# A change to a kernel

A Trainium2 kernel in Tile. Each change is traced through the code before it is run; then its result is given, and at the end why.

## The inputs

From the reference program:

~~~python
D_MODEL = 1024
BATCH = 1
SEQ = 512
DEPTH = 2
GRID_W = 64
CTX_LEN = 256
MLA_HEADS = 4
MLA_Q_RANK = 256
MLA_KV_RANK = 128
MLA_NOPE = 128
MLA_ROPE = 64
MLA_V = 128
MLA_SCALE = (MLA_NOPE + MLA_ROPE) ** -0.5
Q_BLOCK = 128
ROPE_BASE = 10000.0
ML_HEADS = 4
ML_DH = 64
ML_W = ML_HEADS * ML_DH
ML_CHUNK = 128
LRU_W = 256
LRU_BLOCKS = 4
LRU_BD = LRU_W // LRU_BLOCKS
CONV_W = 4
CONV_LEFT = 2
LRU_C = 8.0
D_FF = 4 * D_MODEL
EPS = 1e-6
MLA_IN = MLA_Q_RANK + MLA_KV_RANK + MLA_ROPE
ML_IN = 4 * ML_W + 4 * ML_HEADS
LRU_IN = 2 * LRU_W
D_IN = MLA_IN + ML_IN + LRU_IN
MIX_W = MLA_HEADS * MLA_V + ML_W + LRU_W
kernel_name = "hymba_style_mla_mlstm_rglru_diffusion_trunk"
_drawn_inputs = setup_inputs
def setup_inputs(seed: int = 0) -> dict:
    key = jax.random.key(seed)
    ks = jax.random.split(key, 24)
    L = DEPTH
    nrm = lambda k, shape, s: jax.random.normal(k, shape, jnp.float32) * s
    gk = jax.random.split(ks[11], 4)
    f_bias = jnp.linspace(3.0, 6.0, ML_HEADS, dtype=jnp.float32)
    ml_gate_bias = jnp.concatenate([
        nrm(gk[0], (L, ML_HEADS), 0.1),
        f_bias + nrm(gk[1], (L, ML_HEADS), 0.1),
        nrm(gk[2], (L, ML_HEADS), 0.1),
        f_bias + nrm(gk[3], (L, ML_HEADS), 0.1)], axis=-1)
    a0 = jax.random.uniform(ks[18], (L, 2, LRU_W), jnp.float32, minval=0.9, maxval=0.999)
    return {
        "x": nrm(ks[0], (BATCH, SEQ, D_MODEL), 1.0),
        "c": nrm(ks[1], (BATCH, D_MODEL), 1.0),
        "ctx": nrm(ks[2], (BATCH, CTX_LEN, D_MODEL), 1.0),
        "c_ctx": nrm(ks[3], (D_MODEL,), 1.0),
        "w_mod": nrm(ks[4], (L, D_MODEL, 6 * D_MODEL), 0.5 * D_MODEL ** -0.5),
        "b_mod": nrm(ks[5], (L, 6 * D_MODEL), 0.02),
        "w_in": nrm(ks[6], (L, D_MODEL, D_IN), D_MODEL ** -0.5),
        "mla_g_q": 1.0 + nrm(ks[7], (L, MLA_Q_RANK), 0.1),
        "mla_w_uq": nrm(ks[8], (L, MLA_Q_RANK, MLA_HEADS * (MLA_NOPE + MLA_ROPE)), MLA_Q_RANK ** -0.5),
        "mla_g_kv": 1.0 + nrm(ks[9], (L, MLA_KV_RANK), 0.1),
        "mla_w_ukv": nrm(ks[10], (L, MLA_KV_RANK, MLA_HEADS * (MLA_NOPE + MLA_V)), MLA_KV_RANK ** -0.5),
        "ml_gate_bias": ml_gate_bias,
        "lru_conv_w": nrm(ks[12], (L, CONV_W, LRU_W), CONV_W ** -0.5),
        "lru_conv_b": nrm(ks[13], (L, LRU_W), 0.02),
        "lru_w_a": nrm(ks[14], (L, 2, LRU_BLOCKS, LRU_BD, LRU_BD), LRU_BD ** -0.5),
        "lru_b_a": nrm(ks[15], (L, 2, LRU_W), 0.02),
        "lru_w_x": nrm(ks[16], (L, 2, LRU_BLOCKS, LRU_BD, LRU_BD), LRU_BD ** -0.5),
        "lru_b_x": nrm(ks[17], (L, 2, LRU_W), 0.02),
        "lru_lam": jnp.log(a0) - jnp.log1p(-a0),
        "w_out": nrm(ks[19], (L, MIX_W, D_MODEL), MIX_W ** -0.5),
        "w_ff1": nrm(ks[20], (L, D_MODEL, D_FF), D_MODEL ** -0.5),
        "w_ff2": nrm(ks[21], (L, D_FF, D_MODEL), D_FF ** -0.5),
        "final_g": 1.0 + nrm(ks[22], (D_MODEL,), 0.1),
    }
def setup_inputs(seed=0):
    import zlib
    import numpy as np
    out = dict(_drawn_inputs(seed))
    spreads = {}
    factors = {'mla_g_q': 8.0, 'mla_g_kv': 6.301, 'lru_conv_b': 4.437, 'lru_b_a': 31.519, 'lru_b_x': 8.0}
    for name, (base, spread) in spreads.items():
        noise = np.random.default_rng([zlib.crc32(name.encode()), seed]).standard_normal(out[name].shape)
        drawn = base * np.exp(spread * noise) if base else spread * noise
        out[name] = __import__('jax').numpy.asarray(drawn.astype(out[name].dtype))
    for name, factor in factors.items():
        out[name] = (out[name] * factor).astype(out[name].dtype)
    return out
~~~

## The kernel

This version passes the check below. Parts that the changes do not touch are left out, as marked.

~~~python
from contextlib import ExitStack
import numpy as np
import concourse.bass as bass
import concourse.tile as tile
from concourse import mybir
from concourse._compat import with_exitstack
F32 = mybir.dt.float32
F32R = mybir.dt.float32r
I32 = mybir.dt.int32
AF = mybir.ActivationFunctionType
OP = mybir.AluOpType
AX = mybir.AxisListType
PSUM = bass.MemoryType.PSUM
L = 2
D = 1024
NK = 8
SEQ = 512
CTX = 256
T = CTX + SEQ
NB = T // 128
NF = 32
FB = 4
EPS = 1e-6
H = 4
NOPE = 128
ROPE = 64
VD = 128
QR = 256
KVR = 128
SCALE = (NOPE + ROPE) ** -0.5
DH = 64
GRID_W = 64
NEG = -1e30
COL_CONVW, COL_CONVB, COL_BA, COL_BX, COL_LAM = 0, 8, 10, 14, 18
COL_GQ, COL_GKV, COL_GB, COL_BMOD = 22, 24, 25, 26
NCOL_L = 74
COL_FG = L * NCOL_L
COL_C = COL_FG + 8
NCOLS = COL_C + 16
CST_ID, CST_COS, CST_SIN, CST_MASK = 0, 128, 128 + SEQ, 128 + 2 * SEQ
NCST = 1408
BOTH = [(0, CTX), (CTX, T)]
LAT = [(CTX, T)]
HALVES = [(CTX, CTX + SEQ // 2), (CTX + SEQ // 2, T)]
PO = 1024 - T
@with_exitstack
def trunk_kernel(ctx, tc, ins, out, dbg=None):
    nc = tc.nc
    dma = nc.sync.dma_start
    act = nc.scalar.activation
    V = nc.vector
    mm = nc.tensor.matmul
    const = ctx.enter_context(tc.tile_pool(name="const", bufs=1))
    wp = ctx.enter_context(tc.tile_pool(name="wp", bufs=3))
    sl = ctx.enter_context(tc.tile_pool(name="sl", bufs=1))
    sp = ctx.enter_context(tc.tile_pool(name="sp", bufs=2))
    pp = ctx.enter_context(tc.tile_pool(name="pp", bufs=1, space=PSUM))
    dp = ctx.enter_context(tc.tile_pool(name="dp", bufs=1, space=bass.MemoryType.DRAM))
    gdma = nc.gpsimd.dma_start
    SLOTS = {"u": 16, "z": 16, "lx": 4, "ls": 4, "aw": 3}
    SB = 3120
    def slot(tag, name, dt=F32, shape=None):
        return view(sl.tile([128, SB // 4], dt, tag=tag, bufs=SLOTS[tag], name=name), shape)
    def view(t, shape):
        if shape is None:
            return t[:, :T]
        n = int(np.prod(shape))
        names = "abcd"[:len(shape)]
        return t[:, :n].rearrange(f"p ({' '.join(names)}) -> p {' '.join(names)}",
                                  **{c: v for c, v in zip(names[1:], shape[1:])})
    def ps2(name="p2"):
        return pp.tile([128, 1024], F32, tag="p2", bufs=3, name=name)
    def ps1(name="p1"):
        return pp.tile([128, 512], F32, tag="p1", bufs=2, name=name)
    def dump(key, ap):
        if dbg is not None and key in dbg:
            dma(dbg[key], ap)
    ident = const.tile([128, 128], F32, name="ident")
    dma(ident, ins["cst"][:, CST_ID:CST_ID + 128])
    cols = const.tile([128, NCOLS], F32, name="cols")
    dma(cols, ins["cols"])
    x = [const.tile([128, T], F32, name=f"x{k}") for k in range(NK)]
    cst = const.tile([128, NCST - 128], F32, name="cst")
    cosT, sinT = cst[:, 0:SEQ], cst[:, SEQ:2 * SEQ]
    mask = cst[:, 2 * SEQ:2 * SEQ + 256].rearrange("p (d t) -> p d t", d=2)
    ones = const.tile([128, 1], F32, name="ones")
    nc.any.memset(ones, 1.0)
    fold = const.tile([128, 2], F32, name="fold")
    V.reduce_sum(fold, ident.rearrange("p (j r) -> p r j", j=4)[:, 0:2], axis=AX.X)
    def col(l, c):
        return cols[:, l * NCOL_L + c:l * NCOL_L + c + 1]
    def run(g):
        for _ in g:
            pass
    def chain(*gens):
        for g in gens:
            yield from g
    def slow(g, f):
        for c in g:
            yield f * c
    def weave(*gens):
        at = [[0.0, i, g] for i, g in enumerate(gens)]
        while any(e[2] is not filler for e in at):
            e = min(at)
            c = next(e[2], None)
            if c is None:
                at.remove(e)
            else:
                e[0] += c
                yield c
    def split_raw(src, shape):
        raw = wp.tile(shape, F32, tag="raw", bufs=3, name="raw")
        dma(raw, src)
        hi = wp.tile(shape, F32R, tag="whi", name="whi")
        lo = wp.tile(shape, F32R, tag="wlo", name="wlo")
        nc.scalar.copy(hi, raw)
        V.tensor_tensor(lo, raw, hi.bitcast(F32), op=OP.subtract)
        return hi, lo
    def split_act(src, a, b, tag, name, shape=None, tag2=None):
        hi = slot(tag, name + "h", F32R, shape)
        lo = slot(tag2 or tag, name + "l", F32R, shape)
        h, w = (hi[:, a:b], lo[:, a:b]) if shape is None else (hi, lo)
        nc.scalar.copy(h, src)
        V.tensor_tensor(w, src, h.bitcast(F32), op=OP.subtract)
        return hi, lo
    PASSES = ((0, 0), (0, 1), (1, 0))
    def mm3(dst, w, r, first, last):
        for i, (a, b) in enumerate(PASSES):
            mm(dst, w[a], r[b], start=first and i == 0, stop=last and i == 2)
    def dense(ps, wk, rk, segs, M=128):
        n = len(wk)
        for k in range(n):
            for i, (a, b) in enumerate(PASSES):
                for t0, t1 in segs:
                    mm(ps[:M, PO + t0:PO + t1], wk[k][a], rk[k][b][:, t0:t1],
                       start=(k == 0 and i == 0), stop=(k == n - 1 and i == 2))
            yield 1e-3 * (segs[-1][1] - segs[0][0]) * 1.3
    def rsqrt(v, n):
        s = sp.tile([128, 2, 24], F32, tag="rsq", bufs=2, name="rsq")
        y, t = s[:, 0, :n], s[:, 1, :n]
        V.tensor_scalar(t.bitcast(I32), v.bitcast(I32), 1, None, op0=OP.arith_shift_right)
        V.tensor_scalar(y.bitcast(I32), t.bitcast(I32), -1.0, float(0x5F1FFFF9), op0=OP.mult, op1=OP.add)
        V.tensor_tensor(t, y, y, op=OP.mult)
        V.tensor_tensor(t, t, v, op=OP.mult)
        V.tensor_scalar(t, t, -0.703952253, 0.703952253 * 2.38924456, op0=OP.mult, op1=OP.add)
        V.tensor_tensor(y, y, t, op=OP.mult)
        V.tensor_tensor(t, y, y, op=OP.mult)
        V.tensor_tensor(t, t, v, op=OP.mult)
        V.tensor_scalar(v, t, 0.375, -1.25, op0=OP.mult, op1=OP.add)
        V.tensor_tensor(t, t, v, op=OP.mult)
        V.scalar_tensor_tensor(y, t, 1.875, y, op0=OP.add, op1=OP.mult)
        return y
    class Norm:
        def __init__(self, segs, n, name):
            self.segs, self.n, self.name = segs, n, name
            self.acc = None
        def add(self, c, segs=None):
            a, e = (segs or self.segs)[0][0], (segs or self.segs)[-1][1]
            if self.acc is None:
                self.acc, self.has = slot("z", self.name + "acc"), set()
            if a not in self.has:
                self.has.add(a)
                act(self.acc[:, a:e], c[:, a:e], AF.Square)
            else:
                sq = slot("aw", self.name + "sq")
                act(sq[:, a:e], c[:, a:e], AF.Square)
                V.tensor_tensor(self.acc[:, a:e], self.acc[:, a:e], sq[:, a:e], op=OP.add)
        def columns(self, seg, out=None):
            a, e = seg
            nb = (e - a) // 128
            ps = ps1("nps")
            for i in range(nb):
                mm(ps[:, i:i + 1], self.acc[:, a + 128 * i:a + 128 * i + 128], ones, start=True, stop=True)
            v = sp.tile([128, 24], F32, tag="rsv", bufs=2, name="rsv")
            V.tensor_scalar(v[:, :nb], ps[:, :nb], 1.0 / self.n, EPS, op0=OP.mult, op1=OP.add)
            return ps, rsqrt(v[:, :nb], nb)
        def rinv(self, seg):
            ps, y = self.columns(seg)
            for i in range((seg[1] - seg[0]) // 128):
                mm(ps[:, 128 * i:128 * i + 128], y[:, i:i + 1].to_broadcast([128, 128]), ident, start=True, stop=True)
            return ps[:, :seg[1] - seg[0]]
    cs = const.tile([128, NK, 32], F32, name="cs")
    nc.any.memset(cs, 0.0)
    act(cs[:, :, 0:2], cols[:, COL_C:COL_C + 16].rearrange("p (k r) -> p k r", r=2), AF.Silu)
    modv = [const.tile([128, 6, NK, 2], F32, name=f"mod{l}") for l in range(L)]
    def mod_vec(l, v, pace):
        ps = ps1("modp")
        for k in range(NK):
            w = wp.tile([128, D], F32, tag="raw", bufs=3, name="modw")
# ... lines 190 to 195 left out
        st = sp.tile([128, 256], F32, tag="vw", bufs=2, name="modst")
# ... lines 197 to 209 left out
    def mod_load(l, v, j, tags):
        ws = []
        for i, tag in enumerate(tags):
            w = slot(tag, "modw", shape=[2, 256])
            dma(w, ins["w_mod"][l, 256 * i:256 * i + 256, v * D + 256 * j:v * D + 256 * j + 256]
                .rearrange("(k p) c -> p k c", p=128))
            ws.append(w)
        return ws
    def mod_block(l, v, j, ws):
        ps = ps1("modp")
        for k in range(NK):
            mm(ps[32 * (k % 4):32 * (k % 4) + 32, :256], cs[:, k, :], ws[k // 2][:, k % 2], start=(k < 4), stop=(k >= 4))
        st = sp.tile([128, 256], F32, tag="vw", bufs=2, name="modst")
        V.tensor_copy(st, ps[:, :256])
        pt = ps1("modt")
        b0 = l * NCOL_L + COL_BMOD + v * NK + 2 * j
        for hh in range(2):
            mm(pt[:, 2 * hh:2 * hh + 2], st[:, 128 * hh:128 * hh + 128], fold, start=True, stop=True)
        V.tensor_tensor(modv[l][:, v, 2 * j:2 * j + 2], pt[:, 0:4].rearrange("p (h r) -> p h r", r=2),
                        cols[:, b0:b0 + 2].unsqueeze(2).to_broadcast([128, 2, 2]), op=OP.add)
        if v in (1, 4):
            V.tensor_scalar(modv[l][:, v, 2 * j:2 * j + 2], modv[l][:, v, 2 * j:2 * j + 2], 1.0, None, op0=OP.add)
    def cond(seg):
        return 1 if seg[0] == 0 else 0
    def new_u():
        return [(slot("u", "uh", F32R), slot("u", "ul", F32R)) for _ in range(NK)]
    def modulated(l, v, segs, norm):
        u = new_u()
        for s in segs:
            modulate(l, v, s, norm.rinv(s), range(NK), u)
        return u
    def modulate(l, v, s, rinv, chunks, u):
        r, Q = cond(s), slice(*s)
        for k in chunks:
            xn = slot("aw", "xn")
            scale, shift = [modv[l][:, v + i, k, r:r + 1] for i in (1, 0)]
            V.scalar_tensor_tensor(xn[:, Q], x[k][:, Q], scale, rinv, op0=OP.mult, op1=OP.mult)
            hi, lo = u[k]
            act(hi[:, Q], xn[:, Q], AF.Identity, bias=shift)
            V.scalar_tensor_tensor(lo[:, Q], xn[:, Q], shift, hi[:, Q].bitcast(F32), op0=OP.add, op1=OP.subtract)
    def gated_add(l, v, m, ps, segs):
        for s in segs:
            r = cond(s)
            V.scalar_tensor_tensor(x[m][:, s[0]:s[1]], ps[:, PO + s[0]:PO + s[1]],
                                   modv[l][:, v, m, r:r + 1], x[m][:, s[0]:s[1]],
                                   op0=OP.mult, op1=OP.add)
    def wchunks(hl):
        return [(hl[0][:, k], hl[1][:, k]) for k in range(NK)]
    def out_proj(l, part, y, sweeps, norm=None):
        for segs in sweeps:
            for mp in range(NK // 2):
                w = split_raw(ins["w_outc"][l, part, mp], [128, 2, 4, 128])
                for mi in range(2):
                    m = 2 * mp + mi
                    ps = ps2("outp")
                    yield from dense(ps, [(w[0][:, mi, i], w[1][:, mi, i]) for i in range(4)], y, segs)
                    gated_add(l, 2, m, ps, segs)
                    if norm is not None:
                        norm.add(x[m], segs)
    class First:
        def __init__(self, wks, rk, Ms):
            self.wks, self.rk, self.Ms = wks, rk, Ms
            self.ps = [ps2("first") for _ in wks]
        def step(self, s, k):
            for ps, wk, M in zip(self.ps, self.wks, self.Ms):
                for i, (a, b) in enumerate(PASSES):
                    mm(ps[:M, PO + s[0]:PO + s[1]], wk[k][a][:, :M], self.rk[k][b][:, s[0]:s[1]],
                       start=(k == 0 and i == 0), stop=(k == NK - 1 and i == 2))
    def in_chunk(l, u, c, segs, got, M=128):
        w = wchunks(split_raw(ins["w_inc"][l, c], [128, NK, 128]))
        ps = ps2("inp")
        yield from dense(ps, [(a[:, :M], b[:, :M]) for a, b in w], u, segs, M)
        got(ps)
    def in_gates(l, u, z):
        z["kg"] = slot("z", "kg")
        z["spare"] = [slot("lx", "xp", shape=[SB // 4]) for _ in range(2)]
        z["xb"] = [t[:, :T + 6] for t in z["spare"]]
        for xp in z["xb"]:
            nc.any.memset(xp[:, 0:2], 0.0)
            nc.any.memset(xp[:, CTX + 2:CTX + 5], 0.0)
            nc.any.memset(xp[:, T + 5:T + 6], 0.0)
        w = [wchunks(split_raw(ins["w_inc"][l, c], [128, NK, 128])) for c in range(3)]
        first = First(w, u, [80, 128, 128])
        yield first
        act(z["kg"][:80], first.ps[0][:80, PO:], AF.Identity, bias=col(l, COL_GB)[:80])
        for xp, ps in zip(z["xb"], first.ps[1:]):
            nc.scalar.copy(xp[:, 2:2 + CTX], ps[:, PO:PO + CTX])
            nc.scalar.copy(xp[:, CTX + 5:T + 5], ps[:, PO + CTX:])
    def in_kvq(l, u, z, t0):
        z["kt"] = [slot("z", "kt", shape=[NB, 128]) for _ in range(2)]
        z["vt"] = [slot("z", "vt", shape=[NB, 2, DH + 1]) for _ in range(2)]
        for t in z["vt"]:
            nc.any.memset(t[:, :, :, DH:DH + 1], 1.0)
        for half in range(2):
            ws = [split_raw(ins["w_inkv"][l, half, i], [128, 4, 256]) for i in range(2)]
            for b in range(NB):
                ps = ps2("kvp")
                for k in range(NK):
                    w = ws[k // 4]
                    bs = slice(128 * b, 128 * b + 128)
                    mm3(ps[:, :256], (u[k][0][:, bs], u[k][1][:, bs]),
                        (w[0][:, k % 4], w[1][:, k % 4]), k == 0, k == NK - 1)
                    if k % 2:
                        yield 0.66
                for p in range(2):
                    pv = ps[:, 128 * p:128 * p + 128]
                    if half == 0:
                        nc.scalar.copy(z["kt"][p][:, b], pv)
                    else:
                        nc.scalar.copy(z["vt"][p][:, b, :, 0:DH], pv.rearrange("p (h d) -> p h d", h=2))
        z["q"] = [slot("z", "mlq") for _ in range(2)]
        for c in range(2):
            yield from in_chunk(l, u, 3 + c, BOTH if t0 == 0 else LAT,
                                lambda ps: act(z["q"][c][:, t0:], ps[:, PO + t0:], AF.Copy, scale=DH ** -0.5))
    def in_mla(l, u, z, t0):
        lat = BOTH if t0 == 0 else LAT
        z["ckv"] = slot("z", "ckv")
        def got_kv(ps):
            nc.scalar.copy(z["ckv"], ps[:, PO:])
            norm = Norm(BOTH, KVR, "ckvn")
            norm.add(z["ckv"])
            for s in BOTH:
                V.scalar_tensor_tensor(z["ckv"][:, s[0]:s[1]], z["ckv"][:, s[0]:s[1]], col(l, COL_GKV), norm.rinv(s),
                                       op0=OP.mult, op1=OP.mult)
        yield from in_chunk(l, u, 9, BOTH, got_kv)
        norm = Norm(lat, QR, "cqn")
        z["cq"] = []
        for c in range(2):
            def got(ps):
                norm.add(ps[:, PO:])
                g = col(l, COL_GQ + c)
                hi, lo = slot("z", "cqh", F32R), slot("z", "cql", F32R)
                act(hi[:, t0:], ps[:, PO + t0:], AF.Copy, scale=g)
                V.scalar_tensor_tensor(lo[:, t0:], ps[:, PO + t0:], g, hi[:, t0:].bitcast(F32),
                                       op0=OP.mult, op1=OP.subtract)
                z["cq"].append((hi, lo))
            yield from in_chunk(l, u, 10 + c, lat, got)
        qs = sp.tile([128, 2, NB], F32, tag="qsc", bufs=1, name="qsc")
        for s in lat:
            b = slice(s[0] // 128, s[1] // 128)
            _, y = norm.columns(s)
            V.tensor_scalar(qs[:, 0, b], y, SCALE, None, op0=OP.mult)
            V.tensor_scalar(qs[:, 1, b], y, -SCALE, None, op0=OP.mult)
        z["qsc"] = qs
        yield 0.5
    def in_outgates(l, u, z, t0):
        mla_keys(l, z)
        z["o"] = [slot("z", "o") for _ in range(2)]
        lat = BOTH if t0 == 0 else LAT
        for c in range(2):
            yield from in_chunk(l, u, 7 + c, lat,
                                lambda ps: act(z["o"][c][:, t0:], ps[:, PO + t0:], AF.Tanh, scale=0.5))
        for c in range(2):
            def got(ps):
                g = slot("aw", "gelu")
                act(g[:, t0:], ps[:, PO + t0:], AF.Gelu_apprx_tanh)
                V.tensor_tensor(z["gb"][c][:, t0:], z["gb"][c][:, t0:], g[:, t0:], op=OP.mult)
                dump(f"yC{c}.{l}", z["gb"][c])
            yield from in_chunk(l, u, 5 + c, lat, got)
    def lru(l, z, t0):
        wl = wp.tile([128, 2, 2, 2, 128], F32, tag="raw", bufs=3, name="lruw")
        dma(wl, ins["w_lru"][l])
        lam = cols[:, l * NCOL_L + COL_LAM:l * NCOL_L + COL_LAM + 4]
        t = sp.tile([128, 6, 4], F32, tag="lrus", bufs=1, name="lrus")
# ... lines 374 to 388 left out
        hb = sp.tile([128, 8], F32, tag="lrub", bufs=1, name="lrub")
# ... lines 390 to 392 left out
        for c in range(2):
            xp = z["xb"][c]
            xst = slot("lx", "xs", shape=[SB // 4])
            z["spare"].append(xst)
            xs = xst[:, :T]
            w = [col(l, COL_CONVW + 4 * c + j) for j in range(4)]
# ... lines 399 to 406 left out
            for d in range(2):
                for g in range(2):
# ... lines 409 to 417 left out
                    yield 1.3
            z["spare"] += [sp_[k] for k in ((0, 1), (1, 1), (0, 0), (1, 0)) if k in sp_]
            av, wv = [], []
            for d in range(2):
# ... lines 422 to 451 left out
    R = 36
    def ml_gates(l, z):
        kg = z["kg"]
        def row(tag, name, init=False):
            t = slot(tag, name)[:R]
            if init:
                nc.any.memset(t, 0.0)
            return t
# ... lines 460 to 494 left out
        w = lf
        c3 = lambda ap: ap.rearrange("p (c t) -> p c t", t=128)
        bc = lambda ap, n: ap.unsqueeze(2).to_broadcast([4, n, 128])
        for d, P in ((0, slice(0, 4)), (1, slice(32, 36))):
            end = r[P, 127:T:128] if d == 0 else r[P, 0:T:128]
# ... lines 500 to 503 left out
        P = slice(0, 4)
        V.tensor_copy(w2[P, 0:128], r[P, 0:128])
        V.tensor_tensor(c3(w2[P, 128:]), c3(r[P, 128:]), bc(m[P, 127:T - 1:128], NB - 1), op=OP.add)
        P = slice(32, 36)
# ... lines 508 to 523 left out
        wold = sp.tile([128, 2, 2, NB], F32, tag="wold", bufs=1, name="wold")
# ... lines 525 to 534 left out
        rd = dp.tile([2, 4, T], F32, name=f"r{l}")
# ... lines 536 to 539 left out
    def mlstm(l, z, t0):
        b0 = t0 // 128
        r, colt, wold = z["r"], z["colt"], z["wold"]
        def ccol(i, off, d, h, b):
            c = off + 32 * d + h
            return colt[i][:, b, c:c + 1]
        kT = []
        for c in range(2):
            pt = ps2("kTp")
            for b in range(NB):
                nc.tensor.transpose(pt[:, PO + 128 * b:PO + 128 * b + 128], z["kt"][c][:, b], ident)
            t = view(z["spare"][2 + c], None)
            nc.scalar.copy(t, pt[:, PO:])
            kT.append(t)
            yield 1.3
        order = [list(range(NB)), [1, 0, 5, 4, 3, 2]]
        C = [view(t, [2, NB, DH + 1]) for t in z["spare"][4:6]]
        for i in range(NB - 1):
            for d in range(2):
                b, nb = order[d][i], order[d][i + 1]
                vw = sp.tile([128, H, DH + 1], F32, tag="vw", bufs=2, name="vw")
# ... lines 561 to 572 left out
                    if i == 0:
                        V.tensor_copy(C[d][:, p, nb], kv)
                    else:
                        V.scalar_tensor_tensor(C[d][:, p, nb], C[d][:, p, b], wold[:, d, p, b:b + 1], kv,
                                               op0=OP.mult, op1=OP.add)
                yield 0.6
        nbl = NB - b0
        hsum = [view(t, [NB, 2, DH]) for t in z["spare"][0:2]]
        lat = BOTH if b0 == 0 else LAT
        B = slice(b0, NB)
        for h in range(H):
            p, j = h // 2, h % 2
            hp = slice(64 * j, 64 * j + 64)
            sT = ps2("sT")
            for b in range(b0, NB):
                bs = slice(128 * b, 128 * b + 128)
                mm(sT[:, PO + 128 * b:PO + 128 * b + 128], kT[p][hp, bs], z["q"][p][hp, bs], start=True, stop=True)
            yield 0.8
            for d in range(2):
                wT = slot("aw", "wT")
                gdma(wT[:, t0:], r[d, h:h + 1, t0:].to_broadcast([128, T - t0]))
                for b in range(b0, NB):
                    V.scalar_tensor_tensor(wT[:, 128 * b:128 * b + 128], wT[:, 128 * b:128 * b + 128], ccol(0, 0, d, h, b),
                                           mask[:, d], op0=OP.add, op1=OP.add)
                act(wT[:, t0:], wT[:, t0:], AF.Exp)
                yield 2.0
                V.tensor_tensor(wT[:, t0:], wT[:, t0:], sT[:, PO + t0:], op=OP.mult)
                pn = ps1("pn")
                for b in range(b0, NB):
                    mm(pn[:, 65 * b:65 * b + 65], wT[:, 128 * b:128 * b + 128], z["vt"][p][:, b, j], start=True, stop=True)
                yield 1.2
                pi = ps1("pi")
                first = order[d][0]
                for b in range(b0, NB):
                    if b != first:
                        mm(pi[:, 65 * b:65 * b + 65], z["q"][p][hp, 128 * b:128 * b + 128], C[d][hp, p, b],
                           start=True, stop=True)
                nd = sp.tile([128, NB, DH + 1], F32, tag="nd", bufs=2, name="nd")
                n3 = lambda ps, b_, e_: ps[:, 65 * b_:65 * e_].rearrange("p (b c) -> p b c", c=65)
                spans = [(b0, NB)] if first < b0 else [(a, e) for a, e in ((b0, first), (first + 1, NB)) if a < e]
                for a, e in spans:
                    V.tensor_tensor(nd[:, a:e], n3(pi, a, e),
                                    colt[1][:, a:e, 32 * d + h:32 * d + h + 1].to_broadcast([128, e - a, DH + 1]),
                                    op=OP.mult)
                    V.tensor_tensor(nd[:, a:e], nd[:, a:e], n3(pn, a, e), op=OP.add)
                if first >= b0:
                    V.tensor_copy(nd[:, first], pn[:, 65 * first:65 * first + 65])
                yield 1.2
                den = sp.tile([128, NB, 1], F32, tag="den", bufs=2, name="den")
                dcol = nd[:, B, DH:DH + 1]
                V.scalar_tensor_tensor(den[:, B], dcol, -1.0, dcol, op0=OP.mult, op1=OP.max)
                V.tensor_tensor(den[:, B], den[:, B], colt[1][:, B, 64 + 32 * d + h:65 + 32 * d + h], op=OP.max)
                V.reciprocal(den[:, B], den[:, B])
                rb = den[:, B].to_broadcast([128, nbl, DH])
                if d == 0:
                    V.tensor_tensor(hsum[p][:, B, j], nd[:, B, 0:DH], rb, op=OP.mult)
                else:
                    V.tensor_tensor(nd[:, B, 0:DH], nd[:, B, 0:DH], rb, op=OP.mult)
                    V.tensor_tensor(hsum[p][:, B, j], hsum[p][:, B, j], nd[:, B, 0:DH], op=OP.add)
                yield 0.8
        ms = sp.tile([128, 1, NB, H], F32, tag="hms", bufs=1, name="hms")
        for p in range(2):
            sq = slot("aw", "hsq", shape=[NB, 2, DH])
            act(sq[:, B], hsum[p][:, B], AF.Square)
            V.reduce_sum(ms[:, 0, B, 2 * p:2 * p + 2], sq[:, B], axis=AX.X)
        V.tensor_scalar(ms[:, 0, B], ms[:, 0, B], 4.0 / DH, 4.0 * EPS, op0=OP.mult, op1=OP.add)
        ri = rsqrt(ms[:, 0, B].rearrange("p b h -> p (b h)"), nbl * H).rearrange("p (b h) -> p b h", h=H)
        yield 1.5
        for h in range(H):
            p, j = h // 2, h % 2
            V.tensor_tensor(hsum[p][:, B, j], hsum[p][:, B, j],
                            ri[:, :, h:h + 1].to_broadcast([128, nbl, DH]), op=OP.mult)
            yield 0.4
        for c in range(2):
            pt = ps2("hT")
            for b in range(b0, NB):
                nc.tensor.transpose(pt[:, PO + 128 * b:PO + 128 * b + 128],
                                    hsum[c][:, b].rearrange("p h d -> p (h d)"), ident)
            V.scalar_tensor_tensor(z["o"][c][:, t0:], z["o"][c][:, t0:], 1.0, pt[:, PO + t0:], op0=OP.add, op1=OP.mult)
            dump(f"yB{c}.{l}", z["o"][c])
            yield 1.3
    def wsl(w, a):
        return w[0][:, a:a + 128], w[1][:, a:a + 128]
    def mla_keys(l, z):
        kr, sw = [view(t, None) for t in z["spare"][6:8]]
        kg = z["kg"]
        for g in range(2):
            gdma(kr[64 * g:64 * g + 64], kg[0:64])
        for g in range(4):
            gdma(sw[32 * g:32 * g + 32, CTX:], kg[32 * (1 - g % 2):32 * (1 - g % 2) + 32, CTX:])
        z["krsw"] = kr, sw
    def mla_queries(l, z, t0):
        lat = BOTH if t0 == 0 else LAT
        wr = split_raw(ins["w_uqr"][l], [128, 1024])
        wn = split_raw(ins["w_uqn"][l], [128, 1024])
        wuk = split_raw(ins["w_uk"][l], [128, 512])
        z["qr"], z["qk"], qn = [], [], {}
        def rotary(p):
            x0, x1 = ps2("qrp"), ps2("qrp")
            yield from dense(x0, [wsl(wr, 256 * c + 128 * p) for c in range(2)], z["cq"], lat)
            yield from dense(x1, [wsl(wr, 512 + 256 * c + 128 * p) for c in range(2)], z["cq"], LAT)
            xr, sw = slot("aw", "xr"), slot("aw", "sw")
            if t0 == 0:
                nc.scalar.copy(xr[:, :CTX], x0[:, PO:PO + CTX])
            V.tensor_tensor(sw[:, CTX:], x1[:, PO + CTX:], sinT, op=OP.mult)
            V.tensor_tensor(xr[:, CTX:], x0[:, PO + CTX:], cosT, op=OP.mult)
            V.tensor_tensor(xr[:, CTX:], xr[:, CTX:], sw[:, CTX:], op=OP.add)
            for j in range(2):
                a, b = slice(64 * j, 64 * j + 64), slice(64 - 64 * j, 128 - 64 * j)
                t = slot("u", "qr", F32R)
                nc.scalar.copy(t[a, t0:], xr[a, t0:])
                V.tensor_tensor(t[b, t0:], xr[a, t0:], t[a, t0:].bitcast(F32), op=OP.subtract)
                z["qr"].append(t)
        def nope(h):
            ps = ps2("qnp")
            yield from dense(ps, [wsl(wn, 512 * c + 128 * h) for c in range(2)], z["cq"], lat)
            qn[h] = split_act(ps[:, PO + t0:], t0, T, "u", "qn")
        def latent(h):
            ps = ps2("qkp")
            yield from dense(ps, [wsl(wuk, 128 * h)], [qn.pop(h)], lat)
            z["qk"].append(split_act(ps[:, PO + t0:], t0, T, "uuzz"[h], "qk"))
        def tokens():
            pt = ps2("ckvT")
            for b in range(NB):
                nc.tensor.transpose(pt[:, PO + 128 * b:PO + 128 * b + 128], z["ckv"][:, 128 * b:128 * b + 128], ident)
            z["ckvT"] = split_act(pt[:, PO:], 0, T, "u", "ckvT")
            z["ckvn"] = split_act(z["ckv"], 0, T, "u", "ckv")
            yield 1.0
        def keys():
            kr, sw = z["krsw"]
            V.tensor_tensor(sw[:, CTX:], sw[:, CTX:], sinT, op=OP.mult)
            V.tensor_tensor(kr[:, CTX:], kr[:, CTX:], cosT, op=OP.mult)
            V.tensor_tensor(kr[:, CTX:], kr[:, CTX:], sw[:, CTX:], op=OP.add)
            z["kr"] = split_act(kr, 0, T, "z", "krhl")
            dump(f"kr.{l}", kr)
            yield 1.0
        yield from chain(nope(0), rotary(0), latent(0), nope(1), tokens(), rotary(1), latent(1), nope(2), keys(),
                         nope(3), latent(2), latent(3))
    def attention(l, z, t0):
        lat = BOTH if t0 == 0 else LAT
        ckv, ckvT, kr = z["ckvn"], z["ckvT"], z["kr"]
        raw = wp.tile([128, 512], F32, tag="raw", bufs=3, name="raw")
        dma(raw, ins["w_uv"][l])
        wuv = split_act(raw, 0, 512, "u", "wuv")
        z["yA"] = []
        def scores(b):
            h, hp, qs, nkey = b["h"], b["hp"], b["qs"], b["nkey"]
            qb = qs.start // 128
            ks = [sg for sg in BOTH if sg[1] <= nkey]
            S = ps2("S")
            for i, (wa, ra) in enumerate(PASSES):
                for a, e in ks:
                    mm(S[:, PO + a:PO + e], z["qk"][h][wa][:, qs], ckv[ra][:, a:e], start=(i == 0), stop=False)
            for a, e in ks:
                mm(S[:, PO + a:PO + e], z["qr"][h][:, qs], kr[0][:, a:e], start=False, stop=False)
            for a, e in ks:
                mm(S[:, PO + a:PO + e], z["qr"][h][hp, qs], kr[1][hp, a:e], start=False, stop=True)
            Sv = S[:, PO:PO + nkey]
            mx = sp.tile([128, 4], F32, tag="mx", bufs=4, name="mx")
            V.reduce_max(mx[:, 0:1], Sv, axis=AX.X)
            V.tensor_tensor(mx[:, 1:2], mx[:, 0:1], z["qsc"][:, 1, qb:qb + 1], op=OP.mult)
            pr = slot("aw", "pr")
            act(pr[:, :nkey], Sv, AF.Exp, scale=z["qsc"][:, 0, qb:qb + 1], bias=mx[:, 1:2], accum_out=mx[:, 2:3])
            V.reciprocal(mx[:, 3:4], mx[:, 2:3])
            V.tensor_scalar(pr[:, :nkey], pr[:, :nkey], mx[:, 3:4], None, op0=OP.mult)
            b["pr"] = pr
        def transpose(b):
            nkb, qi, pr = b["nkey"] // 128, b["qi"], b["pr"]
            if qi == 0:
                b["g"]["pT"] = [(slot("lx", "pTh", F32R, [3, 256]), slot("ls", "pTl", F32R, [3, 256]))
                                for _ in range((nkb + 2) // 3)]
            pt = ps2("pT")
            for k in range(nkb):
                nc.tensor.transpose(pt[:, PO + 128 * k:PO + 128 * k + 128], pr[:, 128 * k:128 * k + 128], ident)
            ptv = pt[:, PO:PO + 128 * nkb].rearrange("p (b q) -> p b q", q=128)
            for i, (th, tl) in enumerate(b["g"]["pT"]):
                n = min(3, nkb - 3 * i)
                oh = th[:, :n, 128 * qi:128 * qi + 128]
                nc.scalar.copy(oh, ptv[:, 3 * i:3 * i + n])
                V.tensor_tensor(tl[:, :n, 128 * qi:128 * qi + 128], ptv[:, 3 * i:3 * i + n], oh.bitcast(F32),
                                op=OP.subtract)
        def values(b):
            g, nkb, hd = b["g"], b["nkey"] // 128, b["head"]
            if "ol" not in hd:
                hd["ol"] = (slot("u", "olh", F32R), slot("u", "oll", F32R))
            ol, g0 = hd["ol"], g["g0"]
            py = ps1("py")
            for k in range(nkb):
                pT = g["pT"][k // 3]
                mm3(py[:, :256], wsl(ckvT, 128 * k), (pT[0][:, k % 3], pT[1][:, k % 3]), k == 0, k == nkb - 1)
            nc.scalar.copy(ol[0][:, g0:g0 + 256], py[:, :256])
            V.tensor_tensor(ol[1][:, g0:g0 + 256], py[:, :256], ol[0][:, g0:g0 + 256].bitcast(F32), op=OP.subtract)
            if b["last"]:
                ps = ps2("yA")
                run(dense(ps, [wsl(wuv, VD * b["h"])], [ol], lat))
                z["yA"].append(split_act(ps[:, PO + t0:], t0, T, "zuuz"[b["h"]], "yA"))
        blocks = []
        for h in range(H):
            head = {}
            for s0, s1 in lat:
                for g0 in range(s0, s1, 256):
                    g = {"g0": g0}
                    for qi in range(2):
                        q0 = g0 + 128 * qi
                        blocks.append({"h": h, "hp": slice(64 * (h % 2), 64 * (h % 2) + 64), "qs": slice(q0, q0 + 128),
                                       "nkey": CTX if s0 == 0 else T, "g": g, "qi": qi, "head": head,
                                       "last": q0 + 128 == T})
        n = len(blocks)
        for i in range(n + 2):
            if i < n:
                scores(blocks[i])
                yield 2.0 * blocks[i]["nkey"] / T
            if 0 <= i - 1 < n:
                transpose(blocks[i - 1])
                yield 1.2 * blocks[i - 1]["nkey"] / T
            if 0 <= i - 2 < n and blocks[i - 2]["qi"] == 1:
                values(blocks[i - 2])
                yield 1.9 * blocks[i - 2]["nkey"] / T + blocks[i - 2]["last"]
    def mlp(l, segs, sweeps, u, norm):
        t0 = segs[0][0]
        flat = [s for sw in sweeps for s in sw]
        def act2(f, ps):
            t = slot("aw", "hrelu")
            act(t[:, t0:], ps[:, PO + t0:], AF.Relu)
            act(t[:, t0:], t[:, t0:], AF.Square)
            hi = slot("z", "hh", F32R)
            lo = slot("lx" if f % 2 else "ls", "hl", F32R)
            V.tensor_copy(hi[:, t0:], t[:, t0:])
            V.tensor_tensor(lo[:, t0:], t[:, t0:], hi[:, t0:].bitcast(F32), op=OP.subtract)
            return hi, lo
        def ff1(f):
            hs = []
            if f == 0:
                first = First([wchunks(split_raw(ins["w_ff1c"][l, i], [128, NK, 128])) for i in range(3)], u, [128] * 3)
                for s in flat:
                    for k in range(NK):
                        first.step(s, k)
                hs = [act2(f, ps) for ps in first.ps]
            for i in range(len(hs), FB):
                w = wchunks(split_raw(ins["w_ff1c"][l, f * FB + i], [128, NK, 128]))
                ps = ps2("ff1")
                yield from dense(ps, w, u, segs)
                hs.append(act2(f, ps))
            h[f] = hs
        def ff2(f):
            for sg in sweeps if f == NF // FB - 1 else [segs]:
                for mp in range(NK // 2):
                    w = split_raw(ins["w_ff2c"][l, f, mp], [128, 2, FB, 128])
                    for mi in range(2):
                        m = 2 * mp + mi
                        ps = ps2("ff2")
                        yield from dense(ps, [(w[0][:, mi, i], w[1][:, mi, i]) for i in range(FB)], h[f], sg)
                        gated_add(l, 5, m, ps, sg)
                        if f == NF // FB - 1:
                            norm.add(x[m], sg)
        h = {}
        yield from ff1(0)
        for f in range(1, NF // FB):
            yield from ff1(f)
            yield from ff2(f - 1)
            del h[f - 1]
        yield from ff2(NF // FB - 1)
    tags = iter(["z"] * 13 + ["ls"] * 4 + ["lx"] * 2 + ["z"] * 13)
    mod_loads = lambda j: [mod_load(0, v, j, [next(tags) for _ in range(4)]) for v in range(2)]
    modw = {0: mod_loads(0)}
    norm = Norm(BOTH, D, "n1")
    for k in range(NK):
        dma(x[k][:, :CTX], ins["ctxT"][:, k])
        dma(x[k][:, CTX:], ins["xT"][:, k])
        norm.add(x[k])
    modw[1] = mod_loads(1)
    filler = None
    for l in range(L):
        last = l == L - 1
        segs = LAT if last else BOTH
        sweeps = [[s] for s in (HALVES if last else BOTH)]
        t0 = segs[0][0]
        z = {}
        if l == 0:
            rinv = slot("z", "rinv")
            for s in BOTH:
                nc.scalar.copy(rinv[:, s[0]:s[1]], norm.rinv(s))
            u = new_u()
            mod_blocks = lambda j: [mod_block(0, v, j, modw[j][v]) for v in range(2)]
            mod_blocks(0)
            g = in_gates(l, u, z)
            first = next(g)
            for j in range(4):
                for s in BOTH:
                    modulate(l, 0, s, rinv[:, s[0]:s[1]], (2 * j, 2 * j + 1), u)
                if j < 2:
                    modw[j + 2] = mod_loads(j + 2)
                if j < 3:
                    mod_blocks(j + 1)
                for k in (2 * j, 2 * j + 1):
                    for s in BOTH:
                        first.step(s, k)
            dma(cst, ins["cst"][:, 128:])
        else:
            u = modulated(l, 0, BOTH, norm)
            g = in_gates(l, u, z)
            first = next(g)
            for s in BOTH:
                for k in range(NK):
                    first.step(s, k)
        run(g)
        filler = chain(*[mod_vec(0, v, 2.2) for v in range(2, 5)]) if l == 0 else None
        side = [filler] if filler else []
        run(weave(in_kvq(l, u, z, t0), ml_gates(l, z), lru(l, z, t0), *side))
        run(chain(*side))
        run(weave(chain(in_mla(l, u, z, t0), in_outgates(l, u, z, t0), mla_queries(l, z, t0)),
                  mlstm(l, z, t0)))
        def ybc():
            y = [split_act(t[:, t0:], t0, T, tg, "yBC") for t, tg in zip(z["o"] + z["gb"], "zzzz")]
            yield from out_proj(l, 1, y, [segs])
        run(weave(attention(l, z, t0), slow(ybc(), 3.0)))
        norm = Norm(segs, D, "n2")
        run(out_proj(l, 0, z["yA"], sweeps, norm))
        dump(f"xmid{l}", x[0])
        u = modulated(l, 3, [s for sw in sweeps for s in sw], norm)
        norm = Norm(segs, D, "n1")
        filler = chain(mod_vec(0, 5, 3.0), *[mod_vec(1, v, 8.0) for v in range(6)]) if l == 0 else None
        side = [filler] if filler else []
        run(weave(mlp(l, segs, sweeps, u, norm), *side))
        run(chain(*side))
        dump(f"xend{l}", x[0])
    for s in HALVES:
        rinv = norm.rinv(s)
        for k in range(NK):
            o = slot("aw", "o")
            V.scalar_tensor_tensor(o[:, s[0]:s[1]], x[k][:, s[0]:s[1]], cols[:, COL_FG + k:COL_FG + k + 1],
                                   rinv, op0=OP.mult, op1=OP.mult)
            dma(out[:, k, s[0] - CTX:s[1] - CTX], o[:, s[0]:s[1]])
def _layout(i):
    f = np.float32
    A = np.ascontiguousarray
    a = {}
    a["xT"] = A(i["x"][0].T.reshape(NK, 128, SEQ).transpose(1, 0, 2))
    a["ctxT"] = A(i["ctx"][0].T.reshape(NK, 128, CTX).transpose(1, 0, 2))
    a["w_mod"] = A(i["w_mod"])
    w = i["w_in"]
    cq, ckv, kr = w[:, :, :256], w[:, :, 256:384], w[:, :, 384:448]
    mq, mk, mv, mo, mg = (w[:, :, 448:704], w[:, :, 704:960], w[:, :, 960:1216], w[:, :, 1216:1472],
                          w[:, :, 1472:1488])
    xb, gb = w[:, :, 1488:1744], w[:, :, 1744:2000]
    pad = np.zeros((L, D, 48), f)
    g = np.concatenate([kr, mg, pad, xb, mq, gb, mo, ckv, cq], axis=2)
    a["w_inc"] = A(g.reshape(L, NK, 128, 12, 128).transpose(0, 3, 2, 1, 4))
    kv = np.stack([mk, mv], axis=1)
    a["w_inkv"] = A(kv.reshape(L, 2, 2, 4, 128, 256).transpose(0, 1, 2, 4, 3, 5))
    a["w_outc"] = A(i["w_out"].reshape(L, 2, 4, 128, NK // 2, 2, 128).transpose(0, 1, 4, 3, 5, 2, 6))
    a["w_ff1c"] = A(i["w_ff1"].reshape(L, NK, 128, NF, 128).transpose(0, 3, 2, 1, 4))
    a["w_ff2c"] = A(i["w_ff2"].reshape(L, NF // FB, FB, 128, NK // 2, 2, 128).transpose(0, 1, 4, 3, 5, 2, 6))
    uq = i["mla_w_uq"].reshape(L, 2, 128, H, NOPE + ROPE)
    rows = lambda w: w.reshape(L, 2, 128, -1).transpose(0, 2, 1, 3).reshape(L, 128, -1)
    a["w_uqn"] = A(rows(uq[..., :NOPE]))
    ukv = i["mla_w_ukv"].reshape(L, KVR, H, NOPE + VD)
    ukT = ukv[..., :NOPE].transpose(0, 3, 2, 1).reshape(L, NOPE, H * KVR)
    a["w_uk"] = A(ukT)
    ur = uq[..., NOPE:]
    us = np.concatenate([ur[..., ROPE // 2:], ur[..., :ROPE // 2]], axis=-1)
    a["w_uqr"] = A(np.concatenate([rows(ur), rows(us)], axis=-1))
    a["w_uv"] = A(ukv[..., NOPE:]).reshape(L, KVR, H * VD)
    wl = np.zeros((L, 128, 2, 2, 2, 128), f)
    for gi, nm in enumerate(("lru_w_a", "lru_w_x")):
        for d in range(2):
            for b in range(4):
                o = 64 * (b % 2)
                wl[:, o:o + 64, gi, d, b // 2, o:o + 64] = i[nm][:, d, b]
    a["w_lru"] = wl
    c = np.zeros((128, NCOLS), f)
    for l in range(L):
        o = l * NCOL_L
        c[:, o + COL_CONVW:o + COL_CONVW + 8] = i["lru_conv_w"][l].reshape(4, 2, 128).transpose(2, 1, 0).reshape(128, 8)
        c[:, o + COL_CONVB:o + COL_CONVB + 2] = i["lru_conv_b"][l].reshape(2, 128).T
        for nm, cc in (("lru_b_a", COL_BA), ("lru_b_x", COL_BX), ("lru_lam", COL_LAM)):
            c[:, o + cc:o + cc + 4] = i[nm][l].reshape(4, 128).T
        c[:, o + COL_GQ:o + COL_GQ + 2] = i["mla_g_q"][l].reshape(2, 128).T
        c[:, o + COL_GKV] = i["mla_g_kv"][l]
        c[64:80, o + COL_GB] = i["ml_gate_bias"][l]
        c[:, o + COL_BMOD:o + COL_BMOD + 48] = i["b_mod"][l].reshape(48, 128).T
    c[:, COL_FG:COL_FG + 8] = i["final_g"].reshape(8, 128).T
    cc = np.stack([i["c"][0].reshape(8, 128).T, i["c_ctx"].reshape(8, 128).T], axis=-1)
    c[:, COL_C:COL_C + 16] = cc.reshape(128, 16)
    a["cols"] = c
    k = np.zeros((128, NCST), f)
    k[:, CST_ID:CST_ID + 128] = np.eye(128)
    half = ROPE // 2
    fr = (1.0 / (f(10000.0) ** (np.arange(0, half, 2, dtype=f) / f(half)))).astype(f)
    t = np.arange(SEQ)
    ang = np.concatenate([(t // GRID_W).astype(f)[:, None] * fr, (t % GRID_W).astype(f)[:, None] * fr], axis=1)
    co, si = np.cos(ang).astype(f).T, np.sin(ang).astype(f).T
    k[:, CST_COS:CST_COS + SEQ] = np.tile(co, (4, 1))
    k[:, CST_SIN:CST_SIN + SEQ] = np.concatenate([-si, si, -si, si], axis=0)
    s = np.arange(128)
    k[:, CST_MASK:CST_MASK + 128] = np.where(s[:, None] > s[None, :], NEG, 0)
    k[:, CST_MASK + 128:CST_MASK + 256] = np.where(s[:, None] < s[None, :], NEG, 0)
    a["cst"] = k
    return a
def kernel(**inputs):
    import concourse.bacc as bacc
    from concourse.bass_utils import run_bass_kernel_spmd
    arrays = _layout({k: np.asarray(v) for k, v in inputs.items()})
    nc = bacc.Bacc("TRN2", target_bir_lowering=False, num_devices=1)
    aps = {k: nc.dram_tensor(f"in_{k}", v.shape, mybir.dt.from_np(v.dtype), kind="ExternalInput").ap()
           for k, v in arrays.items()}
    out = nc.dram_tensor("out_T", (128, NK, SEQ), F32, kind="ExternalOutput").ap()
# ... lines 980 to 985 left out
~~~

## The check

Each version is built for the chip and then run in the instruction-level simulator with its race detector on. The run must end, and the outputs must be finite and agree with the reference within bounds. A version can fail by a data race, a semaphore race, a deadlock, NaN or inf, wrong values, a read of memory that it has not written, or a refusal by the build. The simulator fills memory that was never written with NaN and refuses most reads of bytes that still belong to an earlier tile. Tile gives a tile its slot at its first write; tiles of one tag take their slots in the order in which the code first writes them, while other ready work may be reordered; a deadlock over slots is found when the kernel is built. The race detector takes semaphore waits and drains, with what follows from them, as order. Queue order serves between TensorE's matmuls and transposes, except in the row-tile case below; on another engine it does not order a compute instruction's write after an earlier compute instruction's read, whatever the distance. It also counts as data races, when nothing orders them, two engines on one PSUM bank and 32-partition quadrant, reads included; two matmuls from different row tiles of one tiling mode into one bank and quadrant; and two Pool instructions in which different Q7 cores both read or both write the same 16 partitions, the cores being counted from each operand's start partition. A wait on an engine's compute instruction covers its earlier compute instructions. Most reads of SBUF or PSUM bytes last written under another tensor's name are refused, padding included.

## Change 1, to the kernel above

~~~diff
--- before.py
+++ after.py
@@ -834,7 +834,9 @@
         yield from ff2(NF // FB - 1)
     tags = iter(["z"] * 13 + ["ls"] * 4 + ["lx"] * 2 + ["z"] * 13)
     mod_loads = lambda j: [mod_load(0, v, j, [next(tags) for _ in range(4)]) for v in range(2)]
+    mod_blocks = lambda j: [mod_block(0, v, j, modw[j][v]) for v in range(2)]
     modw = {0: mod_loads(0)}
+    mod_blocks(0)
     norm = Norm(BOTH, D, "n1")
     for k in range(NK):
         dma(x[k][:, :CTX], ins["ctxT"][:, k])
@@ -853,8 +855,6 @@
             for s in BOTH:
                 nc.scalar.copy(rinv[:, s[0]:s[1]], norm.rinv(s))
             u = new_u()
-            mod_blocks = lambda j: [mod_block(0, v, j, modw[j][v]) for v in range(2)]
-            mod_blocks(0)
             g = in_gates(l, u, z)
             first = next(g)
             for j in range(4):
@@ -880,12 +880,11 @@
         side = [filler] if filler else []
         run(weave(in_kvq(l, u, z, t0), ml_gates(l, z), lru(l, z, t0), *side))
         run(chain(*side))
-        run(weave(chain(in_mla(l, u, z, t0), in_outgates(l, u, z, t0), mla_queries(l, z, t0)),
-                  mlstm(l, z, t0)))
         def ybc():
             y = [split_act(t[:, t0:], t0, T, tg, "yBC") for t, tg in zip(z["o"] + z["gb"], "zzzz")]
             yield from out_proj(l, 1, y, [segs])
-        run(weave(attention(l, z, t0), slow(ybc(), 3.0)))
+        run(weave(chain(in_mla(l, u, z, t0), in_outgates(l, u, z, t0), mla_queries(l, z, t0), attention(l, z, t0)),
+                  chain(mlstm(l, z, t0), slow(ybc(), 3.0))))
         norm = Norm(segs, D, "n2")
         run(out_proj(l, 0, z["yA"], sweeps, norm))
         dump(f"xmid{l}", x[0])
~~~

### Trace

1. Hunks, in order.
 - Hunks 1 and 2 move the `mod_blocks` lambda and `mod_blocks(0)` ahead of `Norm(BOTH, D, "n1")`. This touches tags `p1` and `vw`, the `modv` columns, and the z slots holding `modw[0]`.
 - Hunk 3 removes the join between the first weave and the attention weave. Strand A becomes in_mla, in_outgates, mla_queries, attention. Strand B becomes mlstm then `slow(ybc(), 3.0)`. The tags mixed anew are z, lx, ls, aw, p1, p2, raw, whi and wlo.

2. Hunks 1 and 2: who writes the operands? `mod_block` reads `cs`, `fold`, `cols` and `modw[0]`. `cs` is memset and given its Silu before this point, `fold` comes from `V.reduce_sum`, `cols` from a DMA, and `modw` is assigned on the line before the call. The lambda looks up `modw[j]` late. The z order stays 8 weight tiles, then `n1acc`. The p1 tiles `modp`/`modt` now come before the norm's `nps`, each drained by a VectorE read. This closes.

3. Hunk 3: when does strand B reach `ybc`? `weave` always runs the strand with the least accumulated cost. Layer 0, t0=0, NB=6.
 - mlstm: kT 2 × 1.3 = 2.6. States 5 × 2 × 0.6 = 6. Each head 0.8 + 2 × (2.0+1.2+1.2+0.8) = 11.2, so 44.8 in all. Tail 1.5 + 4 × 0.4 + 2 × 1.3 = 5.7. Total 59.1 from the printed yields; lines 561 to 572 are left out.
 - Strand A: one `in_chunk` over BOTH is 8 × 0.998 = 7.99. in_mla is 3 × 7.99 + 0.5 = 24.5, in_outgates 4 × 7.99 = 31.9. mla_queries therefore starts near 56.4.
 - Inside it: nope(0) 2.0, rotary(0) 3.3, latent(0) 1.0, nope(1) 2.0, tokens 1.0. rotary(1) begins near 65.7.
 So `ybc` begins at 59.1, in rotary(0), well before rotary(1).

4. Are `ybc`'s inputs ready? `z["o"]` is finished by mlstm's last step, and the `gb` products come from in_outgates, done at 56.4. Data order holds.

5. Do z slots suffice then? If gb is in z (its allocation is not printed), live tiles are cq 4, ckv 1, o 2, gb 2 = 9. Splitting y to 8 tiles leaves 4+1+8 = 13. ckv goes after tokens, giving 12; `krhl` makes 14. nope(3) ends cq, giving 10; qk for heads 2 and 3 makes 14, `yA` of head 0 makes 16. No cycle here.

6. Do whi/wlo suffice? These have `bufs=3`. At its start mla_queries runs `wr = split_raw(...)`, `wn = split_raw(...)`, `wuk = split_raw(...)`: all three slots of each tag. Last readers are rotary(1) for `wr`, nope(3) for `wn`, latent(3) for `wuk`. At 59.1 `out_proj` runs `w = split_raw(ins["w_outc"][l, part, mp], ...)`, a fourth tile. Its `nc.scalar.copy(hi, raw)` can have a slot only after rotary(1)'s matmuls have read `wr`.

7. Can rotary(1) run ahead of that copy? `ybc` then takes `ps = ps2("outp")`, and the first matmul of its `dense`, executed in the same step before any yield, is that tile's first write and needs `w`. rotary(1) takes `x0, x1 = ps2("qrp"), ps2("qrp")` later in the code, and tiles of tag p2 are first written in code order. So: outp's first write waits for `w`; `w` waits for `wr`'s release; that waits for rotary(1)'s matmuls; they write a p2 tile that must follow outp. The other two weights release later still, through qnp and qkp tiles also behind outp. The cycle is closed, independent of timing on the chip.

8. Could the old order hit this? There the weave with mla_queries ended before `ybc` was started, so all three weights had their last readers earlier in the code. The removed join was what kept this safe.

9. Layer 1, briefly. LAT chunks cost 5.3, so mla_queries ends near 55.7, before mlstm's 59.1. Attention's scores(0) and scores(1) overlap mlstm's tail; transpose(0), the first to need lx/ls, comes near 59.7. aw holds at most two `pr` there, since `wT` is finished. No second fault appears.

10. Weighing: the only fault found is the slot cycle of steps 6 and 7, in layer 0, found when the kernel is built. Hidden yields in mlstm would have to add over 6 units to move it past rotary(1), and still more to pass latent(3). The forecast is a deadlock.

Verdict before the run: it deadlocks (chance of passing: 5 in 100).

### Result

The version deadlocked.

~~~text
DeadlockException: Deadlock detected!
Tile whi_2490 (needed by I-2492, InstTensorCopy from kernel.py::116) is waiting for a slot of tag 'whi' (without tag= or offset=, a tile's tag is its name) of pool 'wp' (bufs=3); all of that tag's slots are held by whi_2415, whi_2421, whi_2427.
Tile raw_3131 (needed by I-3132, InstDMACopy from kernel.py::113) is waiting for a slot of tag 'raw' (without tag= or offset=, a tile's tag is its name) of pool 'wp' (bufs=3); all of that tag's slots are held by raw_2488, raw_2707, raw_2801.
If the tiles on a line above must be live at the same time, raise bufs= for their tag or give some of them another tag.
[cut]
~~~

## Trying a fix

Steps 6 and 7 found it: whi_2490 is out_proj's fourth split; whi_2415, whi_2421, whi_2427 are `wr`, `wn`, `wuk`. The raw_3131 line follows, raw_2488 belonging to that stuck split. `ybc` must wait for `mla_queries`; `"yA" in z` marks that without more SBUF.

~~~diff
--- before.py
+++ after.py
@@ -882,4 +882,6 @@
         run(chain(*side))
         def ybc():
+            while "yA" not in z:
+                yield 0.05
             y = [split_act(t[:, t0:], t0, T, tg, "yBC") for t, tg in zip(z["o"] + z["gb"], "zzzz")]
             yield from out_proj(l, 1, y, [segs])
~~~

`attention` sets `z["yA"]` only after latent(3), so all readers of the three weights precede `w_outc` in the code. In layer 0 the order of `scores(0)`, then `ybc`, matches the passing kernel. Each poll adds cost, so `weave` cannot stall. The risk left is layer 1: two scores blocks overlap mlstm's tail with three `aw` slots, but the `wT` tiles are done by then, unless left-out yields shift it. Chance of passing: 87 in 100.

The patched version passed the check.

The run confirms that holding `ybc` until `attention` starts removes the deadlock; it was not run on a chip. It does not prove hunks 1 and 2 separately. The patch cures the fault for the check, but gives up `ybc`'s overlap with `mla_queries` in layer 0. "out_proj's fourth split" is wrong: it is its first, the fourth live `whi` tile. `raw_2488` being its source is likely, from the numbering. That `ybc` "must wait for `mla_queries`" is stricter than the slots ask: by the count, starting it after rotary(1)'s last read of `wr` in the code would leave a `whi` slot free, though no such version was run.

## Why change 1 failed

The deciding rule is that tiles of one tag are first written in code order. It comes from the stated check, and the slot count from `bufs=3`. The p2 link rests on the code, since the shown text names only whi and raw. Before the change, the weave that held `mla_queries` ended before `ybc` began, so every reader of its weights came first.

On a chip. The build stops while the instructions are being ordered, so no program exists and nothing reaches a chip.

The trace in hindsight. Steps 6 and 7 decided it. Recounted: mlstm 2.6 + 6 + 44.8 + 5.7 = 59.1; strand A 24.5 + 31.9 = 56.4; `rotary(1)` near 65.7; layer 1's `mla_queries` ends near 55.7. Step 10 understates its margin: 6.6 units reach only the start of `rotary(1)`, whose last read of `wr` comes near 68.4, so over 9 units would be needed to free a slot.

The message confirms three `whi` holders and a fourth request; the p2 link stays likely. Steps 3, 9 and 10 rested on mlstm yields in left-out lines, and step 5 on the unprinted allocation of gb. The patched version's pass bears out step 9's forecast of no second fault in layer 1, though not its exact costs.

To carry over. When a join between two woven generators is removed, count the tiles of each shared tag that the strands can hold at once against its `bufs`. Where a request finds no free slot, check whether the last readers that would free one come later in the code and themselves depend on that request, directly or through the ordered first writes of another shared tag.
